# A change to a kernel

A Trainium2 kernel in raw Bass. Each change is traced through the code before it is run; then its result is given, and at the end why.

## The inputs

From the reference program:

~~~python
D_MODEL = 1024
BATCH = 1
SEQ = 1024
DEPTH = 2
D_MIX = D_MODEL
A_WIDTH = D_MIX // 2
A_GROUPS = 8
A_GDIM = A_WIDTH // A_GROUPS
CHUNK = 128
B_HEADS = 8
HEAD_DIM = (D_MIX - A_WIDTH) // B_HEADS
B_WIDTH = B_HEADS * HEAD_DIM
IDX_HEADS = 8
IDX_DIM = HEAD_DIM
TOPK_MAX = 256
Q_BLOCK = 128
ROPE_THETA = 10000.0
LN_EPS = 1e-5
ALPHA = (2.0 * DEPTH) ** 0.25
BETA = (8.0 * DEPTH) ** -0.25
SPLITS = (A_WIDTH, A_WIDTH, A_WIDTH, B_WIDTH, HEAD_DIM, HEAD_DIM, B_WIDTH,
          IDX_HEADS * IDX_DIM, IDX_DIM, IDX_HEADS)
D_IN = sum(SPLITS)
SPLIT_POINTS = tuple(int(p) for p in np.cumsum(SPLITS)[:-1])
DEPTH_2 = 1
GRID_W = 64
PLE_DIM = 256
ATT_HEADS = 8
ATT_KV_HEADS = 2
HEAD_DIM_2 = 128
DN_HEADS = 8
DN_DK = 128
DN_DV = 128
CONV_K = 5
CHUNK_2 = 64
EPS = 1e-6
ATT_W = ATT_HEADS * HEAD_DIM_2
KV_W = ATT_KV_HEADS * HEAD_DIM_2
DN_KW = DN_HEADS * DN_DK
DN_VW = DN_HEADS * DN_DV
_drawn_inputs = setup_inputs
def setup_inputs(seed=0):
    out = dict(first_inputs(seed))
    for name, value in second_inputs(seed + 1).items():
        if name != "x":
            out[name + "_2"] = value
    return out
def setup_inputs(seed=0):
    import zlib
    import numpy as np
    out = dict(_drawn_inputs(seed))
    spreads = {}
    factors = {'v_norm_g': 8.0,
     'v_norm_b': 8.0,
     'b_spatial': 8.0,
     'norm_pre_2': 2.885,
     'q_norm_2': 8.0,
     'k_norm_2': 8.0,
     'dn_norm_2': 21.26,
     'norm_post_2': 13.985,
     'ple_norm_2': 18.176}
    for name, (base, spread) in spreads.items():
        noise = np.random.default_rng([zlib.crc32(name.encode()), seed]).standard_normal(out[name].shape)
        drawn = base * np.exp(spread * noise) if base else spread * noise
        out[name] = __import__('jax').numpy.asarray(drawn.astype(out[name].dtype))
    for name, factor in factors.items():
        out[name] = (out[name] * factor).astype(out[name].dtype)
    return out
~~~

## The kernel

This version passes the check below. Parts that the changes do not touch are left out, as marked.

~~~python
from contextlib import ExitStack
import numpy as np
import concourse.bass as bass
from concourse import mybir
F32 = mybir.dt.float32
F32R = mybir.dt.float32r
I32 = mybir.dt.int32
U32 = mybir.dt.uint32
ALU = mybir.AluOpType
ACT = mybir.ActivationFunctionType
AX = mybir.AxisListType.X
P = 128
SEQ = 1024
D = 1024
NT = SEQ // P
KC = D // P
HALF = 512
# ... lines 18 to 21 left out
HEADS = 8
# ... lines 23 to 36 left out
D2 = 128
QH, KVH = 8, 2
# ... lines 39 to 43 left out
AQ0, AK0, AV0, AZ0, DQ0, DK0, DV0, DB0, DA0, DZ0, GA0, GN0, IN_W = O2
PLE = 256
HG = 4
# ... lines 47 to 76 left out
class Core:
    def __init__(self, nc, t, keep):
        self.nc, self.t, self.keep, self.n = nc, t, keep, 0
        self.sems = []
        self.out_stored = [nc.alloc_semaphore(f"out_stored{i}") for i in range(3)]
        self.ps = keep.enter_context(nc.psum_tensor("psum", [P, 8, HALF], F32))
    def sem(self, name):
        self.n += 1
        self.sems.append(self.nc.alloc_semaphore(f"{name}_{self.n}"))
        return self.sems[-1]
# ... lines 87 to 91 left out
    def sb(self, ctx, name, shape, dt=F32, side="left"):
        self.n += 1
        return ctx.enter_context(self.nc.sbuf_tensor(name, shape, dt, side=side))
class Layer:
    def __init__(self, k, ctx):
        l = k.layer
        self.qs = k.sb(ctx, f"qs_{l}", [P, HEADS, SEQ], F32R)
        self.ks = k.sb(ctx, f"ks_{l}", [P, 2, SEQ], F32R)
        self.val = k.sb(ctx, f"val_{l}", [P, NT, 2, HD])
        self.widx = k.sb(ctx, f"widx_{l}", [P, NT, HEADS])
        self.score = k.sb(ctx, f"score_{l}", [P, SC_OFF[-1]])
# ... lines 103 to 119 left out
class Conditioning:
    def __init__(self, k, jobs, wa, homes):
        self.k, self.jobs, self.bufs, self.acc, self.wa = k, jobs, len(wa), homes, wa
        self.pieces = KC * len(jobs)
        self.s_w = [k.sem(f"w_ada{i}") for i in range(len(wa))]
        self.s_zero, self.s_bias, self.s_acc, self.s_col, self.s_kept = (k.sem(n) for n in (
            "acc_zero", "bias_loaded", "accumulated", "mod_columns", "mod_kept"))
# ... lines 127 to 130 left out
    def load_bias(self, sp):
        sp.wait_ge(self.s_zero, 1)
        for acc, (l, part, width) in zip(self.acc, self.jobs):
            row = self.k.t["b_ada"][l:l + 1, part * D:part * D + width].rearrange("a (b q) -> a b q", q=P)
            sp.dma_start(acc[0:1], row).then_inc(self.s_bias, 16)
    def load(self, sp, r):
        j, kc = divmod(r, KC)
# ... lines 138 to 144 left out
        j, kc = divmod(r, KC)
# ... lines 146 to 163 left out
class FirstTile:
    def __init__(self, k, ctx, l):
        self.k, self.l = k, l
        self.w_qi = k.sb(ctx, f"w_qi_{l}", [P, KC, HALF], side="right")
        self.w_sm = k.sb(ctx, f"w_sm_{l}", [P, KC, SMALL], side="right")
        self.x = k.sb(ctx, f"x_first_{l}", [P, D], side="right")
        self.hf = k.sb(ctx, f"hf_first_{l}", [P, KC, P], side="right")
        self.st = k.sb(ctx, f"st_first_{l}", [P, 2, 6], side="right")
        self.mv = k.sb(ctx, f"mv_first_{l}", [P, 2], side="right")
        self.rs = k.sb(ctx, f"rstd_first_{l}", [P, 1], side="right")
        self.power = k.sb(ctx, f"power_first_{l}", [P, 1], side="right")
        (self.s_x, self.s_w, self.s_st, self.s_mv, self.s_pow, self.s_rstd, self.s_xn, self.s_xT, self.s_hf) = (
            k.sem(n) for n in ("first_loaded", "first_w_loaded", "first_stats", "first_mean_var", "first_pow", "first_rstd",
                               "first_xn", "first_xT", "first_hT"))
# ... lines 178 to 207 left out
        for kc in range(KC):
# ... lines 209 to 211 left out
class InputsAhead:
    def __init__(self, k, ctx):
        self.k = k
        self.w0 = k.sb(ctx, "fw0", [P, 2, KC, HALF], F32R, side="right")
        self.hs0 = k.sb(ctx, "fhs0", [P, 2, KC, P], F32R, side="right")
        self.x1 = k.sb(ctx, "fx1", [P, D], side="right")
        self.npre = k.sb(ctx, "npre", [P, KC], side="right")
        self.ss = k.sb(ctx, "fss_ahead", [P, 2], side="right")
        self.rs = k.sb(ctx, "frs_ahead", [P, 2], side="right")
        self.power = k.sb(ctx, "fpow_ahead", [P, 1], side="right")
        (self.s_np, self.s_sx, self.s_pow, self.s_rx, self.s_xn, self.s_xT, self.s_hf, self.s_hi, self.s_lo, self.s_st,
         self.s_whi, self.s_wlo) = (k.sem(n) for n in (
             "pre_norm_loaded", "ahead_squares", "ahead_pow", "ahead_rstd", "ahead_xn", "ahead_xT", "ahead_h_float",
             "ahead_h_hi", "ahead_h_lo", "ahead_h_stored", "ahead_w_hi", "ahead_w_lo"))
        self.s_x = [k.sem(f"ahead_x_loaded{i}") for i in range(2)]
        self.s_w = [k.sem(f"ahead_w_loaded{i}") for i in range(4)]
    def lend(self, stg):
        self.raw = [stg[i // 2][:, (i % 2) * HALF:(i % 2 + 1) * HALF] for i in range(4)]
# ... lines 230 to 269 left out
        for kc in range(KC):
# ... lines 271 to 275 left out
    def split(self, dve):
# ... lines 277 to 298 left out
        block = ctx.enter_context(nc.Block())
# ... lines 300 to 365 left out
def stage_index_inputs(k, l, x_in, h, first):
    nc, t, ps = k.nc, k.t, k.ps
    XB = 2
    with ExitStack() as ctx:
# ... lines 370 to 390 left out
        s_hf, s_hi, s_lo = k.sem("hT_float"), k.sem("hT_hi"), k.sem("hT_lo")
# ... lines 392 to 398 left out
        block = ctx.enter_context(nc.Block())
# ... lines 400 to 513 left out
        def _(dve):
# ... lines 515 to 553 left out
            def hi(n):
# ... lines 555 to 571 left out
def stage_select(k, l, h, block):
    nc, t, ps = k.nc, k.t, k.ps
    BLOCKS = range(FREE_BLOCKS, NT)
    NB = len(BLOCKS)
# ... lines 576 to 584 left out
    with ExitStack() as ctx:
        ring = h.qs[:, :, :].rearrange("p r (x n) -> p r x n", x=2)
        RING, STAGING, LEAD, TMP = HEADS, 3, 2, 4
# ... lines 588 to 591 left out
        tmp = [k.sb(ctx, f"ptmp{i}_{l}", [P, HALF]) for i in range(TMP)]
# ... lines 593 to 604 left out
        kept = k.sb(ctx, f"kept_{l}", [P, NB], U32)
# ... lines 606 to 608 left out
        s_w = [k.sem(f"w_loaded{i}") for i in range(STAGING)]
        s_st = [k.sem(f"stored{i}") for i in range(TMP)]
        s_hi, s_lo, s_used, s_mm, s_ev, s_pre = (k.sem(n) for n in (
# ... lines 612 to 754 left out
        def _(pool):
# ... lines 756 to 770 left out
            def step(bits, i, found):
                r = i if bits is HI_BITS else len(HI_BITS) + i
                last = i == len(bits) - 1
                following = bits[i + 1:i + 3] + [0.0, 0.0]
# ... lines 775 to 890 left out
        done.s_lo, done.slices = s_lo, PRE + SLICES
        done.s_ev, done.s_st, done.TMP = s_ev, s_st, TMP
    return done
def stage_attend(k, l, h, block, done, following):
# ... lines 895 to 902 left out
    with ExitStack() as ctx:
# ... lines 904 to 928 left out
        s_qk, s_msk, s_nm, s_exp, s_ri, s_T, s_pT, s_pv, s_km, s_zs, s_y, s_ch = (k.sem(n) for n in (
            "scores", "masked", "neg_max", "exps", "inverse_sums", "turned", "turned_kept", "values", "mix_kept",
            "z_times_values", "y_b", "dve_chain"))
        s_in, s_hi, s_lo, s_mv, s_rstd, s_vc, s_vg, s_vn, s_uz, s_wm, s_mix, s_pow = (k.sem(n) for n in (
# ... lines 933 to 1312 left out
        following.s_bst, following.s_ast, following.stores = s_bst, s_ast, NT // 2
        following.s_qk, following.scores, following.s_msk = s_qk, N, s_msk
        following.s_pv, following.values = s_pv, N // GH
        following.s_y, following.s_pT, following.turns = s_y, s_pT, turn_at[N]
class OutputAhead:
    LEAD, EARLY_W, STAGING = 3, 3, 4
    ORDER = (1, 2, 3, 0, 4, 5, 6, 7)
    STG_AT = 4 * (HEADS * SEQ + 2 * SEQ + NT * 2 * HD + NT * HEADS + SC_OFF[-1]) + 4 * (17408 + 512)
    def __init__(self, k, l, base):
        self.k, self.l, self.base = k, l, base
        self.stg = [k.nc.alloc_sbuf_tensor_at(f"ostg{i}_{l}", [P, D], F32, offset=base + self.STG_AT + 4 * D * i)
                    for i in range(self.EARLY_W)]
        self.SMALL_AT = self.STG_AT + 4 * D * self.EARLY_W
        self.yf = [k.nc.alloc_sbuf_tensor_at(f"oyf_early{i}_{l}", [P, KC, P], F32,
                                             offset=base + self.SMALL_AT + 256 + 4 * D * i) for i in range(self.LEAD)]
        self.s_wl = [k.sem(f"w_loaded{i}") for i in range(self.STAGING)]
        self.s_yl = [k.sem(f"early_y_loaded{i}") for i in range(self.LEAD)]
    def load_w(self, sp, slices):
        for kc in slices:
# ... lines 1332 to 1336 left out
def stage_first_output(k, l, x_in, x_out, first, ahead, block, begun):
    nc, t, ps = k.nc, k.t, k.ps
    with ExitStack() as ctx:
        w = k.sb(ctx, f"w_out_{l}", [P, 2, KC, D], F32R)
        STAGING, LEAD, SLOTS, ORDER = begun.STAGING, begun.LEAD, 4, begun.ORDER
# ... lines 1342 to 1557 left out
def stage_attention_inputs(k, a, ahead):
# ... lines 1559 to 1565 left out
    SLICES, STAGING = CH * KC, 4
    with ExitStack() as ctx:
# ... lines 1568 to 1570 left out
        hs = [ahead.hs0, k.sb(ctx, "fhs1", [P, 2, KC, P], F32R)]
# ... lines 1572 to 1592 left out
        s_w = [k.sem(f"w_loaded{i}") for i in range(STAGING)]
        s_st = [k.sem(f"h_stored{i}") for i in range(2)]
        block = ctx.enter_context(nc.Block())
        def unit(n, c):
            return UNITS.index((n, c))
        def last(n):
# ... lines 1599 to 1602 left out
        def _(sp):
            win = t["w_in_2"][0].rearrange("(k p) n -> p k n", p=P)
# ... lines 1605 to 1833 left out
def stage_dense_attention(k, a, branch):
# ... lines 1835 to 1839 left out
    with ExitStack() as ctx:
# ... lines 1841 to 1850 left out
        s_qk, s_nm, s_exp, s_ri, s_row, s_rk, s_T, s_pT, s_lo, s_pv, s_o, s_ch = (k.sem(n) for n in (
# ... lines 1852 to 1857 left out
        block = ctx.enter_context(nc.Block())
# ... lines 1859 to 1992 left out
        def _(dve):
# ... lines 1994 to 2015 left out
            for m in range(KVH):
                dve.wait_ge(s_khi, m + 1)
                dve.tensor_tensor(ks[:, 1, m, :], a.kT[:, m, :], ks[:, 0, m, :].bitcast(F32),
                                  ALU.subtract).then_inc(s_klo, 1)
# ... lines 2020 to 2032 left out
class BranchAhead:
    def __init__(self, k, mem_at):
        row = 4 * SEQ
        at = k.nc.alloc_sbuf_tensor_at
        self.h = [at("ahead_bh_hi", [P, SEQ], F32R, offset=mem_at), at("ahead_bh_lo", [P, SEQ], F32R, offset=mem_at + KC * row)]
# ... lines 2038 to 2043 stand in the diff
        self.ms = [k.sb(ctx, f"mms{i}", [P, 2, KC, P], F32R, side="right") for i in range(self.TILES)]
        self.w0 = k.sb(ctx, "mw0", [P, 2, D], F32R, side="right")
        self.s_mhi, self.s_mlo = k.sem("mix_hi_ahead"), k.sem("mix_lo_ahead")
def stage_branch(k, yT, w_branch, gate_off, silu_off, mix_out, y_in=None, mix_in=None, ahead=None, conv=None, first=None):
    nc, t, ps = k.nc, k.t, k.ps
    tag = "n" if mix_in is not None else "a"
    kinds = [(what, c) for what in ("silu", "gate", "branch") for c in range(2)]
    GATED = 4
    RING, STAGING, LEAD, TMP, U = 4, 3, 2, 3, 8
    SLICES = len(kinds) * KC
    DONE = 1 if first else 0
    with ExitStack() as ctx:
        hs = k.sb(ctx, f"bhs{tag}", [P, 2, KC, SEQ], F32R)
        mixT = k.sb(ctx, f"bmix{tag}", [P, KC, SEQ])
# ... lines 2058 to 2064 stand in the diff
        s_hi, s_lo, s_hhi, s_hlo, s_yhi, s_ylo = (k.sem(n) for n in ("w_hi", "w_lo", "hT_hi", "hT_lo", "y_hi", "y_lo"))
        s_used, s_mm, s_act, s_sm, s_in, s_mul, s_add, s_st = (k.sem(n) for n in (
            "slice_used", "projected", "activated", "silu_used", "mix_loaded", "multiplied", "mixed", "stored"))
        s_chi, s_clo = k.sem("conv_hi_ahead"), k.sem("conv_lo_ahead")
        block = ctx.enter_context(nc.Block())
        def loads(n, ring):
            return 16 * (n // ring + 1 - (1 if first and n % ring == 0 else 0))
# ... lines 2072 to 2075 left out
            else:
                eng.wait_ge(s_mm, U * (c + 1))
        @block.sync
# ... lines 2079 to 2084 stand in the diff
                if c == 0:
                    if kc >= 2 + DONE:
                        sp.wait_ge(s_hlo, kc - 1 - DONE)
                    sp.dma_start(hst[kc % 2][:, :], t["hTd"][:, kc, :]).then_inc(s_h[kc % 2], 16)
                if n >= STAGING + DONE:
                    sp.wait_ge(s_lo, n - STAGING + 1 - DONE)
                off = {"silu": silu_off, "gate": gate_off, "branch": 0}[what]
                off += part * HALF
                src = (wbr if what == "branch" else win)[:, kc, off:off + HALF]
                sp.dma_start(stg[n % STAGING][:, :], src).then_inc(s_w[n % STAGING], 16)
                if c == 0 and y_in is not None:
                    sp.dma_start(yT[:, kc, :], y_in[:, kc, :]).then_inc(s_y[kc // 4], 16)
                if conv and c == GATED + 1 and kc == 0:
                    for i in range(2):
                        sp.dma_start(hst[i][:, :].rearrange("p (c n) -> p c n", c=KC),
                                     win[:, :, DK0 + i * D2:DK0 + (i + 1) * D2]).then_inc(s_h[i], 16)
                if conv and c == GATED + 1 and kc == 3:
                    sp.wait_ge(s_clo, 1)
                    sp.dma_start(hst[0][:, :], t["hTd"][:, 0, :]).then_inc(s_h[0], 16)
                if mix_in is not None and c == GATED and kc == KC - 1:
                    sp.wait_ge(s_ylo, KC)
                    sp.dma_start(yT[:, :, :], mix_in).then_inc(s_in, 16)
            if ahead:
                for half in range(2):
                    n = SLICES + half
                    sp.wait_ge(s_lo, n - STAGING + 1)
                    sp.dma_start(stg[n % STAGING][:, :], k.t["w_out_2"][0, 0:P, half * HALF:(half + 1) * HALF]
                                 ).then_inc(s_w[n % STAGING], 16)
            kept = ahead.TILES * P if ahead else 0
            for f in range(KC):
                sp.wait_ge(s_add, 2 * f + 2)
                sp.dma_start(mix_out[:, f, kept:], mixT[:, f, kept:]).then_inc(s_st, 16)
            sp.wait_ge(s_st, 16 * KC)
        @block.tensor
        def _(pe):
            for n in range(SLICES):
                c, kc = divmod(n, KC)
                if c == 0 and kc >= DONE:
                    pe.wait_ge(s_hlo, kc + 1 - DONE)
                if c == GATED:
                    pe.wait_ge(s_ylo, kc + 1)
                if n >= DONE:
                    pe.wait_ge(s_lo, n + 1 - DONE)
                w = ring[:, n % RING] if n >= DONE else first.w[:, :, :]
# ... lines 2129 to 2145 left out
        def _(act):
            def activate(c):
                what, part = kinds[c]
                for m in range(U):
# ... lines 2150 to 2152 left out
                    if what == "silu":
                        if u >= TMP:
                            act.wait_ge(s_sm, u - TMP + 1)
                        act.activation(tmp[u % TMP][:, :], ps[:, m, :], ACT.Silu).then_inc(s_act, 1)
# ... lines 2157 to 2159 left out
            for n in range(DONE, SLICES):
                act.wait_ge(s_w[n % STAGING], loads(n, STAGING))
                if n >= RING:
                    wait_slice(act, n - RING)
                act.activation(ring[:, n % RING, 0, :], stg[n % STAGING][:, :], ACT.Copy).then_inc(s_hi, 1)
                c, kc = divmod(n - LEAD, KC)
                if 0 <= c < GATED and kc == KC - 1:
                    activate(c)
            if ahead:
                for half in range(2):
                    n = SLICES + half
                    act.wait_ge(s_w[n % STAGING], 16 * (n // STAGING + 1))
                    act.activation(ahead.w0[:, 0, half * HALF:(half + 1) * HALF], stg[n % STAGING][:, :],
                                   ACT.Copy).then_inc(s_hi, 1)
                for g in range(2):
                    act.wait_ge(s_add, 8 if g == 0 else 15)
                    for n in range(ahead.TILES):
                        act.activation(ahead.ms[n][:, 0, 4 * g:4 * g + 4, :], mixT[:, 4 * g:4 * g + 4, n * P:(n + 1) * P],
                                       ACT.Copy).then_inc(ahead.s_mhi, 1)
        @block.gpsimd
        def _(pool):
            for n in range(DONE, SLICES):
                c, kc = divmod(n, KC)
                if c == 0:
                    pool.wait_ge(s_hhi, kc + 1 - DONE)
                    pool.tensor_tensor(hs[:, 1, kc, :], hst[kc % 2][:, :], hs[:, 0, kc, :].bitcast(F32),
                                       ALU.subtract).then_inc(s_hlo, 1)
                if c == GATED:
                    pool.wait_ge(s_yhi, kc + 1)
                    pool.tensor_tensor(hs[:, 1, kc, :], yT[:, kc, :], hs[:, 0, kc, :].bitcast(F32),
                                       ALU.subtract).then_inc(s_ylo, 1)
                pool.wait_ge(s_hi, n + 1 - DONE)
                pool.tensor_tensor(ring[:, n % RING, 1, :], stg[n % STAGING][:, :], ring[:, n % RING, 0, :].bitcast(F32),
                                   ALU.subtract).then_inc(s_lo, 1)
            if ahead:
                for half in range(2):
                    n = SLICES + half
                    at = slice(half * HALF, (half + 1) * HALF)
                    pool.wait_ge(s_hi, n + 1)
                    pool.tensor_tensor(ahead.w0[:, 1, at], stg[n % STAGING][:, :], ahead.w0[:, 0, at].bitcast(F32),
                                       ALU.subtract).then_inc(s_lo, 1)
        @block.vector
# ... lines 2202 to 2208 stand in the diff
                f, half = divmod(u, 2)
                if y_in is not None and u % U == 0:
                    dve.wait_ge(s_y[u // U], 64)
                dve.wait_ge(s_act, u + 1)
                dst = yT[:, f, half * HALF:(half + 1) * HALF]
                dve.tensor_tensor(dst, dst, tmp[u % TMP][:, :], ALU.mult).then_inc(s_sm, 1)
            dve.wait_ge(s_sm, 2 * U)
            for kc in range(KC):
                wait_slice(dve, (GATED - 1) * KC + kc)
                dve.tensor_copy(hs[:, 0, kc, :], yT[:, kc, :]).then_inc(s_yhi, 1)
            def mix_low(g):
                for n in range(ahead.TILES):
                    dve.wait_ge(ahead.s_mhi, ahead.TILES * g + n + 1)
                    dve.tensor_tensor(ahead.ms[n][:, 1, 4 * g:4 * g + 4, :], mixT[:, 4 * g:4 * g + 4, n * P:(n + 1) * P],
                                      ahead.ms[n][:, 0, 4 * g:4 * g + 4, :].bitcast(F32),
                                      ALU.subtract).then_inc(ahead.s_mlo, 1)
# ... lines 2225 to 2250 left out
class ConvAhead:
    ROWS, LB = 4 * 3 * HG * D2, 4 * 2 * 16 * HG * 16
    def __init__(self, k, mem_at):
        self.h = k.nc.alloc_sbuf_tensor_at("ahead_h", [P, 2, SEQ], F32R, offset=mem_at + self.ROWS)
        self.w = k.nc.alloc_sbuf_tensor_at("ahead_w", [P, 2, 2, KC * D2], F32R, offset=mem_at + self.ROWS + self.LB)
class Scan:
    def __init__(self, k, ctx, hg):
        def pair(name, *shape):
            return [k.sb(ctx, f"{name}{r}_{hg}", [P, *shape], side="right") for r in range(2)]
        if hg == 0:
            self.jws = k.nc.alloc_sbuf_tensor_at("jws", [P, 2, KC, HG * P // (2 * KC)], F32R,
                                                 offset=k.nc.sbuf_top - 4 * HG * P)
        self.gap = pair("dgap", HG, P)
        self.md = pair("dmd", HG, P)
        self.NLT = pair("dnlt0_", HG, P)
        self.AT = pair("dat0_", HG, P)
        self.NLx = k.sb(ctx, f"dnlx_{hg}", [P, HG, P], side="right")
        self.Lb = k.sb(ctx, f"dlb0_{hg}", [P, 2, 16, HG, 16], side="right")
        self.rows = k.sb(ctx, f"drows_{hg}", [P, 3, HG * D2], side="right")
        self.Rb = [self.rows[:, r].rearrange("p (h q) -> p h q", h=HG) for r in range(2)]
        self.NLT1 = [self.rows[:, 2].rearrange("p (h q) -> p h q", h=HG),
                     k.sb(ctx, f"dnlt1_{hg}", [P, HG, P], side="right")[:, :, :]]
        self.Tc = k.sb(ctx, f"dtc_{hg}", [P, 2, HG, 16], side="right")
        self.part = k.sb(ctx, f"dpart_{hg}", [P, 2, HG, 15], side="right")
        self.subs = 0
        self.s_ti, self.s_sub, self.s_solved = (k.sem(n) for n in ("Tc_init", "subst", "solved"))
        (self.s_relu, self.s_dk, self.s_md, self.s_nbd, self.s_G, self.s_QK, self.s_NLT, self.s_NLx,
         self.s_AT) = (k.sem(n) for n in ("relu", "decay", "masked_decay", "scaled_decay", "G", "QK", "NLT", "NLx",
                                          "AT"))
        self.s_R = [k.sem(f"cum_row{r}") for r in range(2)]
        self.s_bk = [k.sem(f"blocks_stored{r}") for r in range(2)]
        self.s_Lb = [k.sem(f"blocks_loaded{i}") for i in range(2)]
# ... lines 2283 to 2308 left out
def substitute(dve, sc, lb, st, part_of):
    Tc, part = sc.Tc, sc.part
    for m in part_of:
# ... lines 2312 to 2323 left out
        if m == 14:
            dve.engine_nop().then_inc(sc.s_solved, 1)
def stage_conv(k, hg, hs, d, sc, ahead, block):
    nc, t, ps = k.nc, k.t, k.ps
    C = 3 * HG
    PAD = CONV // 2
# ... lines 2330 to 2334 left out
    with ExitStack() as ctx:
        decays = hg == 0
# ... lines 2337 to 2340 left out
            return kc // 2 + (1 if kc % 2 or not ahead else 0)
        wst = [sc.Lb[:, i].rearrange("p m h i -> p (m h i)").rearrange("p (c n) -> p c n", c=KC) for i in range(2)]
# ... lines 2343 to 2349 stand in the diff
        if decays:
            jws = sc.jws
# ... lines 2352 to 2366 left out
        raw = [k.sb(ctx, f"craw{i}_{hg}", [P, SEQ + 2 * PAD]) for i in range(2)]
# ... lines 2368 to 2376 left out
        s_w = [k.sem(f"w_loaded{i}") for i in range(2)]
        s_h = [k.sem(f"hT_loaded{i}") for i in range(STAGING)]
# ... lines 2379 to 2384 left out
        last = Store()
        @block.sync
        def _(sp):
            win = t["w_in_2"][0].rearrange("(k p) n -> p k n", p=P)
            def load_w(c):
                x, h = column(c)
                off = (DQ0, DK0, DV0)[x] + (hg * HG + h) * D2
                if c - BASE >= 2:
                    sp.wait_ge(s_wlo, c - BASE - 1)
                sp.dma_start(wst[c % 2][:, :, :], win[:, :, off:off + D2]).then_inc(s_w[c % 2], 16)
            def prepare_decays():
                sp.dma_start(jw, win[:, :, DB0:DZ0]).then_inc(s_jin, 16)
# ... lines 2397 to 2409 left out
            for i, kc in enumerate(CHUNKS):
                if not ahead and kc == 1:
# ... lines 2412 to 2418 stand in the diff
                    load_w(2)
                if kc == 3:
                    sp.dma_start(taps5[:, :, :], t["conv_w_2"][0].rearrange("c (x n) -> c x n", x=3)
                                 [:, :, hg * HG * D2:(hg + 1) * HG * D2]).then_inc(s_in, 16)
                    if decays:
                        prepare_decays()
            for c in range(3 if ahead else 2, C):
                load_w(c)
                if c == 8:
                    if decays:
                        store_rows()
                    load_rows()
            for st in range(2):
                for r in range(2):
                    load_row(sp, t, sc, hg, st + 1, r)
                sp.wait_ge(sc.s_NLT, 2 * st + 1)
# ... lines 2435 to 2743 left out
            pool.wait_ge(s_pc, HG + 3)
        @block.vector
# ... lines 2746 to 2752 stand in the diff
                    dve.tensor_tensor(ws[kc][:, 1], wst[kc][:, :, :], ws[kc][:, 0].bitcast(F32),
                                      ALU.subtract).then_inc(s_wlo, 1)
                if kc % 2:
                    dve.wait_ge(s_hhi, i + 1)
                    dve.tensor_tensor(hs[:, 1, kc, :], hst[i % STAGING], hs[:, 0, kc, :].bitcast(F32),
                                      ALU.subtract).then_inc(s_hlo[1], 1)
# ... lines 2759 to 2762 left out
            def convolve(c):
# ... lines 2764 to 2766 left out
                r = raw[c % 2]
# ... lines 2768 to 2828 left out
            for c in range(C - 1):
# ... lines 2830 to 2833 left out
                if decays and c == 3:
                    soft_decays()
                if decays and c == 4:
# ... lines 2837 to 2847 left out
                if c == 9:
                    for r in range(2):
                        attend(r)
                    substitute(dve, sc, sc.Lb, 0, range(0, 10))
            substitute(dve, sc, sc.Lb, 0, range(10, 15))
# ... lines 2853 to 2859 stand in the diff
    with ExitStack() as ctx:
        def pair(name, *shape):
            return [k.sb(ctx, f"{name}{r}_{hg}", [P, *shape]) for r in range(2)]
# ... lines 2863 to 2868 stand in the diff
        T = pair("dti", HG, P)
        X = pair("dx", HG, P)
        Lb = [sc.Lb, k.sb(ctx, f"dlb1_{hg}", [P, 2, 16, HG, 16])]
# ... lines 2872 to 2876 left out
        odT = pair("dodT", HG, P)
# ... lines 2878 to 2889 left out
        (s_m, s_S0, s_wide, s_turn, s_Xp, s_X, s_Y, s_mg, s_last, s_KS, s_QS, s_rhs,
         s_P, s_new, s_AV, s_KV, s_o, s_Ss, s_S, s_kTs, s_qTs, s_kds, s_ch) = (k.sem(n) for n in names)
        s_dk, s_md, s_nbd, s_G, s_QK, s_NLT, s_NLx, s_AT = (
            sc.s_dk, sc.s_md, sc.s_nbd, sc.s_G, sc.s_QK, sc.s_NLT, sc.s_NLx, sc.s_AT)
        s_bk, s_ti, s_solved = sc.s_bk, sc.s_ti, sc.s_solved
# ... lines 2895 to 2900 stand in the diff
            return 1 <= st < NT
        def tile_of(st, r):
# ... lines 2903 to 2918 left out
        def halves(r):
            lo, hi = slice(0, 64), slice(64, P)
            return (lo, hi) if r == 0 else (hi, lo)
# ... lines 2922 to 2926 left out
        def _(sp):
            def store_normed(st):
                i = st - NORMED[0]
# ... lines 2930 to 2935 stand in the diff
                    sp.wait_ge(s_qTs, u - 1)
                sp.dma_start(ecR[r][:, :, :].rearrange("p h q -> p (h q)"), row_of(t["ecT"], hg, tile_of(st, r), r)).then_inc(s_ec[r], 16)
            sp.wait_ge(last.s_mm, 2 * (last.column + 1))
            sp.dma_start(merge[:, :, :], t["c_merge"]).then_inc(s_m, 16)
            for r in range(2):
                load_blocks(sp, t, sc, 1, r, Lb[1])
            for r in range(2):
                load_ec(0, r)
            for now in TIMES:
# ... lines 2945 to 2947 left out
                if now >= 0 and ahead(now + 2):
                    sp.wait_ge(s_NLT, 2 * (now + 2) + 1)
# ... lines 2950 to 2955 left out
                if now >= 0 and ahead(now + 2):
                    sp.wait_ge(s_solved, now + 1)
                    for r in range(2):
                        load_blocks(sp, t, sc, now + 2, r, Lb[(now + 2) % 2])
                if now == 0:
# ... lines 2961 to 2969 stand in the diff
        def _(pe):
            def gram(st, r):
                u = 2 * st + r
                if u == 4:
                    pe.wait_ge(last.s_raw, 2 * (last.column + 1))
                else:
                    pe.wait_ge(s_NLT, u)
# ... lines 2977 to 2979 left out
                if u > 4:
                    pe.wait_ge(s_AT, u)
# ... lines 2982 to 2984 left out
            def queries(r):
                pe.wait_ge(s_NLT, 2 + r + 1)
# ... lines 2987 to 3005 left out
            def last_left(st):
                for r in range(2):
                    pe.wait_ge(s_half, 2 * st + r + 1)
                for h in range(HG):
                    for r in range(2):
                        lo, hi = halves(r)
# ... lines 3012 to 3014 left out
            def last_right(st):
                for r in range(2):
                    pe.wait_ge(s_X, 3 * 2 * st + 4 + r + 1)
                for h in range(HG):
                    for r in range(2):
                        lo, hi = halves(r)
# ... lines 3021 to 3124 left out
        def _(act):
# ... lines 3126 to 3142 left out
            def keep_x(st, r, s):
# ... lines 3144 to 3149 left out
                if s == 2:
                    lo, hi = halves(r)
                    act.activation(X[r][hi, :, lo], lbank(r)[hi, :, lo], ACT.Copy).then_inc(s_X, 1)
                else:
                    act.activation(low(X[r], r, s), low(lbank(r), r, s), ACT.Copy).then_inc(s_X, 1)
            def merge_half(st, r):
                act.wait_ge(s_mg, 4 * st + 2 + r + 1)
                for b in (0, 64):
                    lo, hi = slice(b, b + 32), slice(b + 32, b + 64)
                    rows, cs = (lo, hi) if r == 0 else (hi, lo)
                    ins = act.activation(TT[st % 3][r][rows, :, cs], lbank(r)[rows, :, cs], ACT.Copy)
                ins.then_inc(s_half, 1)
            def merge_last(st, r):
                act.wait_ge(s_Y, 3 * 2 * st + 4 + r + 1)
                lo, hi = halves(r)
                act.activation(TT[st % 3][r][lo, :, hi], lbank(r)[lo, :, hi], ACT.Copy).then_inc(s_last, 1)
            def square(st):
                i = st - NORMED[0]
                for r in range(2):
                    act.wait_ge(s_o, 2 * st + r + 1)
                    if i:
# ... lines 3171 to 3176 stand in the diff
                for r in range(2):
                    act.wait_ge(s_oT, 2 * i + r + 1)
                    if i:
                        act.wait_ge(s_ost[r], 16 * i)
                    act.activation(odT[r][:, :, :], gbank(r), ACT.Copy, scale=wn[:, 0:1]).then_inc(s_ok, 1)
            for now in TIMES[:-1]:
                prep, inv, scan = ahead(now + 3), on(now), on(now - 1)
                if now == -1:
                    decay(2, 0)
                    decay(2, 1)
                    last.keep(last.column - 1)
                    continue
                if now == 0:
# ... lines 3190 to 3193 left out
                    last.silu(last.column)
# ... lines 3195 to 3230 left out
                if inv:
                    merge_last(now, 0)
# ... lines 3233 to 3238 stand in the diff
            square(NT - 1)
            keep_normed(NT - 2)
            keep_normed(NT - 1)
        @block.gpsimd
        def _(pool):
# ... lines 3244 to 3248 left out
            def set_norm():
                pool.wait_ge(last.s_T, 2 * HG)
# ... lines 3251 to 3279 left out
            def widen(st, r):
# ... lines 3281 to 3283 left out
                if r == 1 and st:
                    pool.wait_ge(s_Xp, 3 * 2 * (st - 1) + 4 + r + 1)
# ... lines 3286 to 3289 left out
            def scale_rows(st, r):
# ... lines 3291 to 3297 left out
                    return
                if st:
# ... lines 3300 to 3305 stand in the diff
                    pool.wait_ge(last.s_mm, 2 * (last.column + 1))
                    widen(0, 0)
# ... lines 3308 to 3310 left out
                if now == 0:
                    clear(S, s_S0)
                    pool.wait_ge(last.s_cv, last.column + 1)
# ... lines 3314 to 3324 left out
                        start_blocks(now + 2)
                if inv:
# ... lines 3327 to 3332 stand in the diff
            link = chainer(dve, s_ch)
            def turn_first(st, r):
                u = 2 * st + r
                dve.wait_ge(s_wide, u + 1)
                if r == 0 and st:
                    dve.wait_ge(s_Xp, 3 * 2 * (st - 1) + 4 + r + 1)
# ... lines 3339 to 3342 left out
            def decayed(st, r):
# ... lines 3344 to 3346 left out
                if st >= 3:
                    dve.wait_ge(s_Xp, 3 * 2 * (st - 3) + 4 + r + 1)
# ... lines 3349 to 3490 left out
def stage_mix_out(k, x3, wg, kept):
    nc, t, ps = k.nc, k.t, k.ps
    THREE = ((0, 0), (0, 1), (1, 0))
    LEAD, SLOTS, STAGING, SLICES = kept.TILES, 4, 3, 2 * KC
    FIRST = 2
    with ExitStack() as ctx:
# ... lines 3497 to 3501 left out
        tmp = k.sb(ctx, "mtmp", [P, D])
# ... lines 3503 to 3505 left out
        s_np, s_mhi, s_mlo, s_whi, s_wlo, s_mm, s_ss, s_rs, s_y, s_x3, s_pc = (k.sem(n) for n in (
# ... lines 3507 to 3510 left out
        s_w = [k.sem(f"w_loaded{i}") for i in range(STAGING)]
        block = ctx.enter_context(nc.Block())
# ... lines 3513 to 3549 left out
        def _(pe):
            def part(n, kc, half):
                for x, (a, b) in enumerate(THREE):
                    at = slice(half * HALF, (half + 1) * HALF)
# ... lines 3554 to 3634 left out
def stage_ple(k, x3, wg):
# ... lines 3636 to 3638 left out
    with ExitStack() as ctx:
# ... lines 3640 to 3650 left out
        s_w, s_pn, s_p, s_whi, s_wlo, s_pT, s_phi, s_plo, s_xT, s_xhi, s_xlo = (k.sem(n) for n in (
# ... lines 3652 to 3655 left out
        block = ctx.enter_context(nc.Block())
# ... lines 3657 to 3825 left out
def second_block(k, inputs, early):
    t = k.t
    with ExitStack() as att:
        a = Store()
        with ExitStack() as qkv:
            branch_ahead = BranchAhead(k, k.nc.sbuf_base)
# ... lines 3832 to 3836 left out
            conv_ahead = ConvAhead(k, k.nc.sbuf_top - 4 * QH * SEQ)
            a.oT = k.sb(att, "attT", [P, QH, SEQ], side="right")
            stage_dense_attention(k, a, branch_ahead)
        stage_branch(k, a.oT, t["w_br_att_2"], GA0, silu_off=AZ0, mix_out=t["mixd"],
# ... lines 3841 to 3846 stand in the diff
        d.cum = k.sb(delta, "d_cum", [P, 2, NT, DH])
        d.ed = k.sb(delta, "d_ed", [P, 2, NT, DH])
        d.et = k.sb(delta, "d_et", [P, 2, NT, DH])
        d.beta = k.sb(delta, "d_beta", [P, 2, NT, DH])
        d.nbeta = k.sb(delta, "d_nbeta", [P, 2, NT, DH])
        with ExitStack() as heads:
# ... lines 3853 to 3858 stand in the diff
                with ExitStack() as early:
                    sc = Scan(k, early, hg)
# ... lines 3861 to 3874 stand in the diff
        stage_mix_out(k, x3, wg, kept)
        mixing.close()
        stage_ple(k, x3, wg)
_INS = ["x", "c", "positions", "w_ada", "b_ada", "w_in", "v_norm_g", "v_norm_b", "w_spatial", "b_spatial",
        "w_out", "ln_g", "ln_b", "p_2", "norm_pre_2", "w_in_2", "q_norm_2", "k_norm_2", "conv_w_2", "a_log_2",
        "dt_bias_2", "dn_norm_2", "w_br_att_2", "w_br_dn_2", "w_out_2", "norm_post_2", "w_ple_proj_2",
# ... lines 3881 to 3886 left out
def declare(nc, arrays):
# ... lines 3888 to 3890 left out
    for n, shape in (("x1", (SEQ, D)), ("x2", (SEQ, D)), ("pj", (4, P, NT, HALF)),
                     ("pj_zbT", (P, 4, SEQ)), ("yTd", (P, KC, SEQ)), ("mixd", (P, KC, SEQ)), ("mixd2", (P, KC, SEQ)), ("hTd", (P, KC, SEQ)), ("od", (P, DH, SEQ))):
# ... lines 3893 to 3901 left out
~~~

## The check

Each version is built for the chip and then run in the instruction-level simulator with its race detector on. The run must end, and the outputs must be finite and agree with the reference within bounds. A version can fail by a data race, a semaphore race, a deadlock, NaN or inf, wrong values, a read of memory that it has not written, or a refusal by the build. The simulator fills memory that was never written with NaN and refuses most reads of bytes that still belong to an earlier tile.

## Change 1, to the kernel above

~~~diff
--- before.py
+++ after.py
@@ -2038,6 +2038,17 @@
         self.h_in = at("ahead_bh_in", [P, SEQ], F32, offset=mem_at + 4 * row)
         self.w_in = at("ahead_bw_in", [P, HALF], F32, offset=mem_at + 5 * row)
         self.w = at("ahead_bw", [P, 2, HALF], F32R, offset=mem_at + (KC - 1) * row)
+        self.w_chunk = KC - 1
+class DeltaBranchAhead:
+    W_CHUNK = 6
+    def __init__(self, k, mem_at, lo_at):
+        row = 4 * SEQ
+        at = k.nc.alloc_sbuf_tensor_at
+        self.lo_at, self.w_chunk = lo_at, self.W_CHUNK
+        self.h = [at("next_bh_hi", [P, SEQ], F32R, offset=mem_at), at("next_bh_lo", [P, SEQ], F32R, offset=lo_at)]
+        self.w_in = at("next_bw_in", [P, HALF], F32, offset=mem_at + 2 * row)
+        self.h_in = at("next_bh_in", [P, SEQ], F32, offset=mem_at + 5 * row)
+        self.w = at("next_bw", [P, 2, HALF], F32R, offset=mem_at + self.W_CHUNK * row)
 class MixAhead:
     TILES = 3
     def __init__(self, k, ctx):
@@ -2058,7 +2069,11 @@
         ring = k.sb(ctx, f"bring{tag}", [P, RING, 2, HALF], F32R)
         stg = [k.sb(ctx, f"bstg{tag}{i}", [P, HALF]) for i in range(STAGING)]
         hst = [k.sb(ctx, f"bhst{tag}{i}", [P, SEQ]) for i in range(2)]
-        tmp = [k.sb(ctx, f"btmp{tag}{i}", [P, HALF]) for i in range(TMP)]
+        tmp = [k.sb(ctx, f"btmp{tag}{i}", [P, HALF]) for i in range(TMP - 1)]
+        if mix_in is not None:
+            assert nc.sbuf_base == first.lo_at
+            k.sb(ctx, "bh_lo_held", [P, SEQ])
+        tmp.append(k.sb(ctx, f"btmp{tag}{TMP - 1}", [P, HALF]))
         s_w = [k.sem(f"w_loaded{i}") for i in range(STAGING)]
         s_h = [k.sem(f"hT_loaded{i}") for i in range(2)]
         s_y = [k.sem(f"y_loaded{i}") for i in range(2)]
@@ -2079,6 +2094,8 @@
         def _(sp):
             win = t["w_in_2"][0].rearrange("(k p) n -> p k n", p=P)
             wbr = w_branch[0].rearrange("(k p) n -> p k n", p=P)
+            for kc in range(DONE if y_in is not None else 0):
+                sp.dma_start(yT[:, kc, :], y_in[:, kc, :]).then_inc(s_y[kc // 4], 16)
             for n in range(DONE, SLICES):
                 c, kc = divmod(n, KC)
                 what, part = kinds[c]
@@ -2202,7 +2219,7 @@
         def _(dve):
             for kc in range(DONE, KC):
                 dve.wait_ge(s_h[kc % 2], loads(kc, 2))
-                if first and kc == KC - 1:
+                if first and kc == first.w_chunk:
                     dve.wait_ge(s_used, 1)
                 dve.tensor_copy(hs[:, 0, kc, :], hst[kc % 2][:, :]).then_inc(s_hhi, 1)
             for u in range(2 * U):
@@ -2343,7 +2360,8 @@
         ws = [k.sb(ctx, f"cws{i}_{hg}", [P, 2, KC, D2], F32R) for i in range(2)]
         free = d.vtok[:, :, :, :].rearrange("p n h d -> p (n h d)")
         STAGING = 3
-        hst = [free[:, i * SEQ:(i + 1) * SEQ] for i in range(STAGING)]
+        HELD = 0 if decays else 2
+        hst = [free[:, (i + 1 if HELD else i) % STAGING * SEQ:((i + 1 if HELD else i) % STAGING + 1) * SEQ] for i in range(STAGING)]
         sq = free[:, (HG - 1) * SEQ:HG * SEQ]
         sqq = free[:, 0:SEQ]
         rows = free[:, 2 * SEQ:2 * SEQ + 2 * P].rearrange("p (x q) -> p x q", x=2)
@@ -2412,7 +2430,8 @@
                     load_w(1)
                 if i >= STAGING:
                     sp.wait_ge(s_hlo[CHUNKS[i - STAGING] % 2], low_count(CHUNKS[i - STAGING]))
-                sp.dma_start(hst[i % STAGING], t["hTd"][:, kc, :]).then_inc(s_h[i % STAGING], 16)
+                if i >= HELD:
+                    sp.dma_start(hst[i % STAGING], t["hTd"][:, kc, :]).then_inc(s_h[i % STAGING], 16)
                 if ahead and i == 5:
                     sp.wait_ge(s_first, 1)
                     sp.wait_ge(s_copied, 1)
@@ -2746,7 +2765,8 @@
         def _(dve):
             link = chainer(dve, s_ch)
             for i, kc in enumerate(CHUNKS):
-                dve.wait_ge(s_h[i % STAGING], 16 * (i // STAGING + 1))
+                if i >= HELD:
+                    dve.wait_ge(s_h[i % STAGING], 16 * (i // STAGING + (0 if i % STAGING < HELD else 1)))
                 dve.tensor_copy(hs[:, 0, kc, :], hst[i % STAGING]).then_inc(s_hhi, 1)
                 if not ahead and kc < 2:
                     dve.wait_ge(s_whi, kc + 1)
@@ -2853,7 +2873,7 @@
             last.convolve = convolve
         last.column, last.s_mm, last.s_raw, last.s_cv, last.s_T, last.s_vk = C - 1, s_mm, s_raw, s_cv, s_T, s_vk
     return last
-def stage_delta(k, hg, d, sc, block, last):
+def stage_delta(k, hg, d, sc, block, last, following):
     nc, t, ps = k.nc, k.t, k.ps
     h0 = hg * HG
     B16 = P // BLK
@@ -2863,6 +2883,7 @@
         merge = k.sb(ctx, f"merge_{hg}", [P, 2, P])
         ecR = pair("decrow", HG, P)
         gap, md, NLx = sc.gap, sc.md, sc.NLx
+        spare = nc.sbuf_base
         NLT = [sc.NLT, sc.NLT1, pair("dnlt2_", HG, P)]
         AT = [sc.AT] + [pair(f"dat{i}_", HG, P) for i in range(1, 4)]
         TT = [pair(f"dtt{i}_", HG, P) for i in range(3)]
@@ -2895,6 +2916,17 @@
         s_half, s_X0 = k.sem("half_merged"), k.sem("X_zero")
         s_ec = [k.sem(f"ec_row{r}") for r in range(2)]
         TIMES = range(-1, NT + 1)
+        s_nl = [k.sem(f"next_loaded{i}") for i in range(3)]
+        s_nc, s_nhi, s_nlo = k.sem("next_chunks_loaded"), k.sem("next_hi"), k.sem("next_lo")
+        if hg == 0:
+            w_next = [nc.alloc_sbuf_tensor_at(f"next_cw{i}", [P, KC * D2], F32, offset=spare + 4 * KC * D2 * i) for i in range(2)]
+            h_next = Lb[1][:, 0].rearrange("p m h i -> p (m h i)")
+            split = ((w_next[0][:, :], following.w[:, 0, 0], following.w[:, 0, 1]),
+                     (w_next[1][:, :], following.w[:, 1, 0], following.w[:, 1, 1]),
+                     (h_next, following.h[:, 0], following.h[:, 1]))
+        else:
+            split = ((following.w_in[:, :], following.w[:, 0], following.w[:, 1]),
+                     (following.h_in[:, :], following.h[0][:, :], following.h[1][:, :]))
         def on(st):
             return 0 <= st < NT
         def ahead(st):
@@ -2930,6 +2962,25 @@
                 for r in range(2):
                     sp.wait_ge(s_ok, 2 * i + r + 1)
                     sp.dma_start(t["od"][:, h0:h0 + HG, tk(st, r)], odT[r][:, :, :]).then_inc(s_ost[r], 16)
+            def load_next():
+                win = t["w_in_2"][0].rearrange("(k p) n -> p k n", p=P)
+                if hg == 0:
+                    sp.wait_ge(s_Xp, 6 * (NT - 2))
+                    sp.wait_ge(s_AV, 2 * (NT - 2))
+                    for i in range(2):
+                        off = DK0 + (HG + i) * D2
+                        sp.dma_start(split[i][0].rearrange("p (c n) -> p c n", c=KC), win[:, :, off:off + D2]).then_inc(s_nl[i], 16)
+                    sp.wait_ge(s_solved, NT)
+                    sp.dma_start(split[2][0], t["hTd"][:, 0, :]).then_inc(s_nl[2], 16)
+                    sp.wait_ge(s_rhs, 2 * (NT - 2))
+                    free = d.vtok[:, :, :, :].rearrange("p n h d -> p (n h d)")
+                    for i in range(2):
+                        sp.dma_start(free[:, (i + 1) * SEQ:(i + 2) * SEQ], t["hTd"][:, i + 1, :]).then_inc(s_nc, 16)
+                else:
+                    sp.wait_ge(s_kds, 2 * (NT - 2))
+                    sp.dma_start(split[0][0], win[:, 0, DZ0:DZ0 + HALF]).then_inc(s_nl[0], 16)
+                    sp.wait_ge(s_rhs, 2 * (NT - 2))
+                    sp.dma_start(split[1][0], t["hTd"][:, 0, :]).then_inc(s_nl[1], 16)
             def load_ec(st, r):
                 u = 2 * st + r
                 if st:
@@ -2961,9 +3012,13 @@
                     sp.wait_ge(last.s_vk, HG)
                     sp.dma_start(wn[:, :], t["dn_norm_2"].rearrange("a d -> d a"),
                                  allow_slow_non_contiguous=True).then_inc(s_wn, 16)
+                if now == NT - 1:
+                    load_next()
                 if now - 2 in NORMED:
                     store_normed(now - 2)
             store_normed(NT - 1)
+            if hg == 0:
+                sp.wait_ge(s_nc, 32)
             for r in range(2):
                 sp.wait_ge(s_ost[r], 16 * len(NORMED))
         @block.tensor
@@ -3171,6 +3226,14 @@
                         act.wait_ge(s_sum, 2 * (i - 1) + r + 1)
                     act.activation(sq[r][:, :], d.o[:, tile_of(st, r), :, :].rearrange("p h d -> p (h d)"),
                                    ACT.Square).then_inc(s_sq, 1)
+            def next_hi():
+                act.wait_ge(s_solved, NT)
+                act.wait_ge(s_NLT, 2 * NT)
+                act.wait_ge(s_AT, 2 * NT)
+                act.wait_ge(s_kds, 2 * (NT - 1))
+                for i, (raw, hi, lo) in enumerate(split):
+                    act.wait_ge(s_nl[i], 16)
+                    act.activation(hi, raw, ACT.Copy).then_inc(s_nhi, 1)
             def keep_normed(st):
                 i = st - NORMED[0]
                 act.wait_ge(s_wn, 16)
@@ -3233,6 +3296,8 @@
                     merge_last(now, 1)
                 if prep:
                     weigh(now + 3, 1)
+                if now == NT - 1:
+                    next_hi()
                 if now - 2 in NORMED:
                     keep_normed(now - 2)
             square(NT - 2)
@@ -3300,6 +3365,10 @@
                     pool.wait_ge(s_KV, u - 1)
                 pool.tensor_tensor(kds[r][:, :, :], d.ktok[:, tile_of(st, r), :, :], bc(cols(d.ed, st, r), 2, D2),
                                    ALU.mult).then_inc(s_kds, 1)
+            def next_lo():
+                for i, (raw, hi, lo) in enumerate(split):
+                    pool.wait_ge(s_nhi, i + 1)
+                    pool.tensor_tensor(lo, raw, hi.bitcast(F32), ALU.subtract).then_inc(s_nlo, 1)
             for now in TIMES:
                 prep, sub, inv = ahead(now + 3), on(now + 1), on(now)
                 if now == -1:
@@ -3327,6 +3396,8 @@
                     scale_rows(now, 1)
                 if now == 0:
                     set_norm()
+                if now == NT - 1:
+                    next_lo()
             norm_factor(NT - 1)
         @block.vector
         def _(dve):
@@ -3841,6 +3912,7 @@
                      conv=conv_ahead, first=branch_ahead)
     k.recycle_semaphores()
     mixing = ExitStack()
+    LO_AT = 4 * (SEQ * 2 * KC + SEQ * KC + 4 * 2 * HALF + 3 * HALF + 2 * SEQ + 2 * HALF)
     with ExitStack() as delta:
         d = Store()
         d.g = k.sb(delta, "d_g", [P, 2, NT, DH])
@@ -3853,6 +3925,7 @@
             d.rq = k.sb(heads, "d_rq", [P, HG, NT])
             d.qT = k.sb(heads, "d_qT", [P, HG, SEQ])
             d.kT = k.sb(heads, "d_kT", [P, HG, SEQ])
+            tok_at = k.nc.sbuf_base
             d.ktok = k.sb(heads, "d_ktok", [P, NT, HG, D2])
             d.vtok = k.sb(heads, "d_vtok", [P, NT, HG, D2])
             for hg in range(DH // HG):
@@ -3861,14 +3934,18 @@
                     with k.nc.Block() as block:
                         with ExitStack() as conv:
                             hs = k.sb(conv, f"hTs_{hg}", [P, 2, KC, SEQ], F32R)
-                            last = stage_conv(k, hg, hs, d, sc, conv_ahead if hg == 0 else None, block)
+                            last = stage_conv(k, hg, hs, d, sc, conv_ahead, block)
                         with ExitStack() as scan:
                             d.o = k.sb(scan, f"d_o_{hg}", [P, NT, HG, D2])
-                            stage_delta(k, hg, d, sc, block, last)
+                            if hg:
+                                branch_ahead = DeltaBranchAhead(k, tok_at, tok_at + LO_AT)
+                            stage_delta(k, hg, d, sc, block, last, branch_ahead if hg else conv_ahead)
                 k.recycle_semaphores()
         odT = k.sb(delta, "odT", [P, DH, SEQ])
+        k.sb(delta, "od_pad", [P, (tok_at - k.nc.sbuf_base) // 4])
         kept = MixAhead(k, mixing)
-        stage_branch(k, odT, t["w_br_dn_2"], GN0, silu_off=DZ0, y_in=t["od"], mix_in=t["mixd"], mix_out=t["mixd2"], ahead=kept)
+        stage_branch(k, odT, t["w_br_dn_2"], GN0, silu_off=DZ0, y_in=t["od"], mix_in=t["mixd"], mix_out=t["mixd2"], ahead=kept,
+                     first=branch_ahead)
     with ExitStack() as out:
         x3 = k.sb(out, "x3", [P, NT, D])
         wg = k.sb(out, "pwg", [P, 2, KC, D], F32R)
~~~

### Trace

1. Hunks in order.
- `BranchAhead` gains `w_chunk`. `DeltaBranchAhead` places `h`, `w_in`, `h_in` and `w` over `mem_at` rows 0, 2, 5 and 6, with lo at `lo_at`.
- `stage_branch` splits `tmp` around `bh_lo_held` and asserts the base.
- SP preloads `yT` chunk 0. DVE's `s_used` wait moves to `first.w_chunk`.
- `stage_conv` rotates `hst` by `HELD` and skips held loads and waits.
- `stage_delta` gets `spare`, `s_nl`, `s_nc`, `s_nhi`, `s_nlo`, `split`, `load_next`, `next_hi` and `next_lo`.
- `second_block` adds `LO_AT`, `tok_at` and `od_pad`, passes `conv_ahead` to both head groups, and calls the second `stage_branch` with `first=branch_ahead` beside `ahead=kept`.

2. Layout. `d.ktok` is 8·4·128·4 = 16384 bytes, four rows of 4096, and `d.vtok` is the next four. A row holds two tiles. So hi covers ktok tiles 0–1, `w_in` ktok 4–5, `h_in` vtok 2–3 and `w` vtok 4–5. `LO_AT` = 4·(16384+8192+4096+1536+2048+1024) = 133120, which equals `hs`, `mixT`, `ring`, `stg`, `hst` and two `tmp`. The assert holds if `hs` starts at `tok_at`. `odT` is 32768 bytes, as are `qT` plus `kT`; `rq` adds 128, so the pad is 32 elements and `hs` does start there.

3. Space. The left side of the second branch is 3072+32768+128+133120+4096+2048 = 175232 bytes above the base. `MixAhead` on the right is 3·8192+8192 = 32768. The sum is 208000 plus the base, against 212992 by the Trainium skill's SBUF page (224 KiB less 16 KiB). The base is left out; 4992 bytes remain for it. No overflow is shown.

4. `hg == 0`, `load_next`. `w_next[0]` lies on `dnlt2_` (steps 2 and 5) and `w_next[1]` on `dat1_` (steps 1 and 5). `s_Xp >= 36` and `s_AV >= 12` cover steps 0 to 5, at six and two increments a step. `Lb[1]` is refilled after `s_solved >= 8`, the last substitution. vtok rows 1 and 2 (tiles 2–5) are loaded after `s_rhs >= 12`. SP ends with `s_nc >= 32`, both full DMA counts, so the held chunks land before the block closes.

5. Do the splits overwrite live scan buffers? From the top of SBUF, `conv_ahead.w` covers `NLx`, `AT[0]`, `NLT[0]`, `md` and half of `gap`. ACT's `next_hi` follows `merge_last(now, 1)`, which waits `s_Y` for step 7, and adds `s_NLT >= 16` and `s_AT >= 16`. `s_solved >= 8` frees `sc.Lb` for `h`. Closed as far as the printed lines go.

6. `hg == 1`. ACT writes the hi half of `w` on vtok 4 after `s_kds >= 14`, and Pool's lo half on vtok 5 follows. The printed `pool.wait_ge(s_KV, u - 1)` at u = 13 needs twelve KV products, which follow the right-hand sides of step 5. Row 0 of ktok also rests on `s_kds >= 14`; the early `return` in `scale_rows` has its condition left out. What lies at `lo_at` in the delta stage is in left-out allocations, so nothing is claimed there.

7. Conv with `HELD = 2`. `hst` becomes rows 1, 2, 0. With `CHUNKS` starting at 1, i = 0 and 1 are chunks 1 and 2, matching `free[(i+1)*SEQ:...]`. DVE waits: i = 2 → `s_h[2]` 16, i = 3 → `s_h[0]` 16, i = 5 → `s_h[2]` 32, i = 6 → `s_h[0]` 32. Each equals the loads issued so far on that semaphore.

8. Second branch, opening trips. `DONE` is now 1. The new preload supplies `yT` chunk 0, so `s_y[0]` reaches 64. `loads(3, 3)` = 16·(3//3+1−1) = 16 agrees with one load on `s_w[0]`, since n = 0 is skipped. `w` sits on `hs[:, 0, 6]`, and `first.w_chunk` = 6 makes DVE wait `s_used`. How PE picks the lo half of chunk 0 is left out.

9. Second branch, the tail. Does the `if ahead:` code allow for the skipped slice? `SLICES` = 6·8 = 48 and `STAGING` = 3. SP loads slices 1 to 47, then n = 48 and 49. Before n = 48 it waits `s_lo >= 46`; Pool makes 47 increments for slices 1–47, so both tail loads (46, then 47) are issued.

10. ACT's tail waits `act.wait_ge(s_w[n % STAGING], 16 * (n // STAGING + 1))`, not `loads(n, STAGING)`. For n = 48 that is `s_w[0] >= 16·17` = 272. Loads on `s_w[0]` are n = 3, 6, …, 45, which is 15, and n = 48, the sixteenth: 256 in all. n = 49 goes to `s_w[1]`. No printed line adds to `s_w[0]` again, and SP's loop is printed whole. The wait can never be met.

11. Was this combination present before? The earlier second call had `ahead=kept` without `first`, so n = 0 was loaded and 272 was reached. The call with `first=branch_ahead` passes no `ahead`. The new call is the first to have both.

12. Consequences. ACT stops before `ahead.w0` and `ahead.ms`. Pool's `pool.wait_ge(s_hi, n + 1)` asks for 49 at n = 48, while ACT has given 47; it stops too. DVE's `mix_low` waits on `ahead.s_mhi`, which never rises. The block cannot close.

13. Weighing. The 272-against-256 wait fails on every schedule and comes from printed lines. The unseen placement at `lo_at`, the PE's choice of lo operand and the tight space are only possibilities. The forecast is a run that hangs at the end of the second branch's ACT queue.

Verdict before the run: it deadlocks (chance of passing: 3 in 100).

### Result

The version deadlocked.

~~~text
DeadlockException: Deadlock detected!
simulate(): machine quiescent with 19 timeline(s) still parked — deadlock:
  core 0 I-30337: parked on SemWait { wait: SyncWait { sync_type: semaphore, id: 124, ant_name: Some("mixed_1046"), wait_mode: sem_ge_imm, wait_value: Some(10), wait_reg: None }, receive_overhead_ns: 0 }
  core 0 I-31819: parked on SemWait { wait: SyncWait { sync_type: semaphore, id: 105, ant_name: Some("w_loaded0_1027"), wait_mode: sem_ge_imm, wait_value: Some(272), wait_reg: None }, receive_overhead_ns: 8 }
  core 0 I-31957: parked on SemWait { wait: SyncWait { sync_type: semaphore, id: 112, ant_name: Some("w_hi_1034"), wait_mode: sem_ge_imm, wait_value: Some(49), wait_reg: None }, receive_overhead_ns: 35 }
  core 0 I-32069: parked on SemWait { wait: SyncWait { sync_type: semaphore, id: 103, ant_name: Some("mix_hi_ahead_1013"), wait_mode: sem_ge_imm, wait_value: Some(1), wait_reg: None }, receive_overhead_ns: 7 }
[cut]
~~~

## Trying a fix

Steps 10 and 12 found it: `w_loaded0_1027` stands at 256 against ACT's 272, and `w_hi_1034` waits for 49. Both tail counts must drop skipped slice 0; Pool's would hang even after ACT's repair. SP's tail wait carries the same slip harmlessly and is mended too.

~~~diff
--- before.py
+++ after.py
@@ -2125,5 +2125,5 @@
                 for half in range(2):
                     n = SLICES + half
-                    sp.wait_ge(s_lo, n - STAGING + 1)
+                    sp.wait_ge(s_lo, n - STAGING + 1 - DONE)
                     sp.dma_start(stg[n % STAGING][:, :], k.t["w_out_2"][0, 0:P, half * HALF:(half + 1) * HALF]
                                  ).then_inc(s_w[n % STAGING], 16)
@@ -2186,5 +2186,5 @@
                 for half in range(2):
                     n = SLICES + half
-                    act.wait_ge(s_w[n % STAGING], 16 * (n // STAGING + 1))
+                    act.wait_ge(s_w[n % STAGING], loads(n, STAGING))
                     act.activation(ahead.w0[:, 0, half * HALF:(half + 1) * HALF], stg[n % STAGING][:, :],
                                    ACT.Copy).then_inc(s_hi, 1)
@@ -2213,5 +2213,5 @@
                     n = SLICES + half
                     at = slice(half * HALF, (half + 1) * HALF)
-                    pool.wait_ge(s_hi, n + 1)
+                    pool.wait_ge(s_hi, n + 1 - DONE)
                     pool.tensor_tensor(ahead.w0[:, 1, at], stg[n % STAGING][:, :], ahead.w0[:, 0, at].bitcast(F32),
                                        ALU.subtract).then_inc(s_lo, 1)
~~~

ACT now waits for 256 on `s_w[0]` and 272 on `s_w[1]`, Pool for 48 and 49 on `s_hi`, SP for 45 and 46 on `s_lo`; slices 45 and 46 are the last users of the two buffers. All counts are reached. The remaining risk is what the hang hid: wrong values from the lo half of chunk 0, whose selection on PE is left out. The build and the earlier stages got past already. Chance of passing: 83 in 100.

The patched version passed the check.

The run confirms that the repaired tail counts let the second branch finish within the check's bounds; the patched version was not run on a chip. The patch cures the fault and adds no order: the ACT and Pool waits now match their supply, and SP's wait loses one slice of excess. No part of the change is given up. No run tested the three hunks apart. The printed lines show no further place to mend.

## Why change 1 failed

The rule comes from the code: a wait must not ask for more increments than its semaphore receives. In the kernel before the change no call had both `first` and `ahead`; the call with `ahead` loaded slice 0, so the tail's count from 0 was right. A chip would hang as well: the Trainium skill's page on debugging hangs names an unsatisfiable semaphore wait as a cause.

The trace in hindsight. The forecast was right. Steps 10 and 12 decided it. One detail of step 2 is false, without effect on the forecast: `w_in` is `[P, HALF]`, 512·4 = 2048 bytes, which is one tile, so it covers ktok tile 4 alone and not 4–5. Steps 4, 5, 6, 7 and 8 leaned partly on left-out lines: the increments on `s_AV` and which steps use each `NLT` and `AT` buffer, the remaining scan accesses, the early `return` in `scale_rows` and the order of KV products after right-hand sides, the first entry of `CHUNKS`, and the PE's lo operand. The patched version keeps all of these and the tight space of step 3 unchanged, so the check accepts them; the check is not a run on a chip.

To carry over. When a prefetch makes a loop start at a later slice, recount every wait in the tail that continues the same slice numbering, for each semaphore separately. Do so above all when a call first combines two options that no earlier call used together.
